# A change to a kernel

A Trainium2 kernel in raw Bass. Each change is traced through the code before it is run; then its result is given, and at the end why.

## The inputs

From the reference program:

~~~python
D_MODEL = 1024
BATCH = 1
SEQ = 2048
DEPTH = 2
DEC_BATCH = 8
DEC_SEQ = 4
PAST_LEN = 4096
PAGE_SIZE = 128
HEAD_DIM = 128
H_A = 4
H_B = 4
H_C = 4
H_D = 4
W_A = H_A * HEAD_DIM
W_B = H_B * HEAD_DIM
W_C = H_C * HEAD_DIM
W_D = H_D * HEAD_DIM
CONV_W = 4
CHUNK = 64
Q_BLOCK = 128
D_BRANCHES = ((128, 1), (512, 4), (2048, 16))
D_WIN_MAX = 2048
RET_DECAY_EXP0 = 5.0
ALIBI_MAX_BIAS = 8.0
FORGET_BIAS_INIT = 3.0
EPS = 1e-6
N_EVEN = (DEPTH + 1) // 2
N_ODD = DEPTH // 2
EVEN_SPLITS = (W_A, W_A, W_A, W_A, H_A, H_A, W_B, W_B, W_B, W_B)
ODD_SPLITS = (W_C, W_C, W_C, W_C, H_C, W_D, W_D, W_D, W_D)
EVEN_IN = 4 * W_A + 2 * H_A + 4 * W_B
ODD_IN = 4 * W_C + H_C + 4 * W_D
kernel_name = 'hybrid_deltanet_retention_fox_dilated_step'
F32 = jnp.float32
~~~

The reference program's inputs, by name, type and shape:

~~~text
x_prompt: float32 [1, 2048, 1024]
x_sample: float32 [8, 4, 1024]
cache_fox_k: float32 [320, 1, 128, 4, 128]
cache_fox_v: float32 [320, 1, 128, 4, 128]
cache_fox_logf: float32 [320, 1, 128, 4]
page_table: int32 [8, 32]
cache_win_k: float32 [1, 8, 2048, 4, 128]
cache_win_v: float32 [1, 8, 2048, 4, 128]
state_delta: float32 [1, 8, 4, 128, 128]
state_delta_conv: float32 [1, 8, 3, 1536]
state_ret: float32 [1, 8, 4, 128, 128]
norm_even: float32 [1, 1024]
w_in_even: float32 [1, 1024, 4104]
conv_w: float32 [1, 4, 1536]
a_log: float32 [1, 4]
dt_bias: float32 [1, 4]
a_norm: float32 [1, 128]
b_norm: float32 [1, 512]
w_out_even: float32 [1, 1024, 1024]
norm_odd: float32 [1, 1024]
w_in_odd: float32 [1, 1024, 4100]
c_q_norm: float32 [1, 128]
c_k_norm: float32 [1, 128]
f_bias: float32 [1, 4]
d_q_norm: float32 [1, 128]
d_k_norm: float32 [1, 128]
w_out_odd: float32 [1, 1024, 1024]
~~~

## The kernel

This version passes the check below. Parts that the changes do not touch are left out, as marked.

~~~python
from contextlib import ExitStack
import numpy as np
import concourse.bass as bass
from concourse import mybir
from concourse.alu_op_type import AluOpType as ALU
F32 = mybir.dt.float32
I32 = mybir.dt.int32
ACT = mybir.ActivationFunctionType
X = mybir.AxisListType.X
P = 128
D_MODEL = 1024
KT = D_MODEL // P
T = 2048
TILES = T // P
B = 8
L = 4
TS = B * L
NT = T + TS
CH = 416
NC = NT // CH
H = 4
HD = H * P
G = 4
PAGE = 128
NPG = 32
NPHYS = 320
WBUF = 2048
WT = 7
# ... lines 29 to 34 left out
def shape_constants():
    i = np.arange(P)
    f = np.float32
    lower = i[:, None] > i[None, :]
    c = {
        "ident": np.eye(P), "ones": np.ones((P, P)),
        "not_lower": np.where(lower, 0, BIG), "not_causal": np.where(lower, BIG, 0),
# ... lines 42 to 44 left out
        c[f"under{2 * s}"] = (i[:, None] // (2 * s) == i[None, :] // (2 * s)) & (i[:, None] // s > i[None, :] // s)
    c["causal_bias"] = np.where(i[None, :] > i[:, None], -BIG, 0)
    c["later"] = lower
    s = np.arange(TS)
    same = s[:, None] // L == s[None, :] // L
    pad = lambda a: np.pad(a, ((0, P - a.shape[0]), (0, 0)))
    c["s_not_lower"] = pad(np.where(same & (s[:, None] > s[None, :]), 0, BIG))
    c["s_not_causal"] = pad(np.where(same & (s[:, None] <= s[None, :]), 0, BIG))
    c["s_last"] = pad(same & (s[None, :] % L == L - 1))
    c["s_prefix"] = pad(same & (s[:, None] <= s[None, :]))
# ... lines 55 to 62 stand in the diff
        n = ((d >= 0) & (d <= 128)).astype(int) + ((d >= 0) & (d <= 512) & (d % 4 == 0)) \
            + ((d >= 0) & (d <= 2048) & (d % 16 == 0))
        return n
    def bias(d, h):
        n = reach(d)
        return np.where(n > 0, np.log(np.maximum(n, 1)) - slope[h] * d, -BIG)
    new = np.stack([np.where(same, bias(s[None, :] - s[:, None], h), -BIG) for h in range(H)], 1)
    c["s_window"] = np.pad(new.reshape(TS, H * TS), ((0, P - TS), (0, 0)))
    rows = window_rows().reshape(WT, P)
    past = np.zeros((P, WT, H, L))
    for h in range(H):
        for q in range(L):
            past[:, :, h, q] = bias(WBUF + q - rows, h).T
    c["window_past"] = past.reshape(P, -1)
    names, cols, at = {}, [], 0
    for k, v in c.items():
        v = np.asarray(v, f)
# ... lines 80 to 82 left out
    pack = np.concatenate(cols, 1)
    m = np.arange(T)
    window = np.stack([bias(i[:, None] + (T - P) - m[None, :], h) for h in range(H)]).astype(f)
    lg = np.log1p(-np.exp2(-5.0 - np.arange(H, dtype=np.float64)))
    ret = np.zeros((H, P, RET), f)
    for h in range(H):
        d = i[None, :] - i[:, None]
        ret[h, :, 0:P] = np.where(d >= 0, np.exp(np.maximum(d, 0) * lg[h]) * SCALE, 0)
        ret[h, :, P:2 * P] = np.exp((i + 1.0) * lg[h])[None, :]
        ret[h, :, 256] = np.exp((P - 1.0 - i) * lg[h]) * SCALE
        ret[h, :, 257] = np.exp(P * lg[h])
        ds = s[None, :] - s[:, None]
        ret[h, :TS, 258:290] = np.where(same & (ds >= 0), np.exp(np.maximum(ds, 0) * lg[h]) * SCALE, 0)
        ret[h, :, 290:322] = np.exp((s % L + 1.0) * lg[h])[None, :]
        ret[h, :TS, 322] = np.exp((L - 1.0 - s % L) * lg[h]) * SCALE
        ret[h, :, 323] = np.exp(L * lg[h])
    reset = np.ones((1, NT), f)
    reset[0, 0:T:P] = 0
    reset[0, T::L] = 0
    return {"c_pack": pack, "c_window": window, "c_ret": ret, "c_reset": reset}, names
RET = 324
def window_rows():
    g = np.arange(96)[:, None] * 16 + np.arange(4)[None, :]
    return np.concatenate([g.reshape(-1), np.arange(1536, 2048)])
# ... lines 107 to 135 left out
def load_tokens(nc, k, io):
    with ExitStack() as c:
# ... lines 138 to 144 left out
        conv_rows = c.enter_context(nc.sbuf_tensor("conv_rows", [28, 3 * HD], F32))
# ... lines 146 to 170 left out
        def _(pe):
            pe.wait_ge(const_loaded, 16)
            pe.wait_ge(rows_loaded, 32)
            for j in range(12):
                last = pe.transpose(k.ps[2][:, j * 28:(j + 1) * 28], conv_rows[:, j * P:(j + 1) * P], k.c("ident")[0:28, 0:28])
            last.then_inc(rows_turned, 1)
            for t in range(TILES + 1):
                n = P if t < TILES else TS
                pe.wait_ge(x_loaded[t % SLOTS], 16 * (t // SLOTS + 1))
                for half, copied in ((0, left_copied), (1, right_copied)):
                    if t >= 1:
                        pe.wait_ge(copied, t)
                    for j in range(4):
                        kk = 4 * half + j
                        last = pe.transpose(k.ps[half][:, j * P:j * P + n], xrow[0:n, t % SLOTS, kk * P:(kk + 1) * P],
                                            k.c("ident")[0:n, 0:n])
# ... lines 187 to 197 left out
        def _(act):
            for t in range(TILES + 1):
                n = P if t < TILES else TS
                act.wait_ge(x_turned, 2 * t + 2)
                act.copy(k.xT[:, 4:8, t * P:t * P + n],
# ... lines 203 to 247 left out
def row_gates_even(nc, k, io):
    with ExitStack() as c:
# ... lines 250 to 255 left out
        rows = c.enter_context(nc.sbuf_tensor("rows", [36, NT], F32))
# ... lines 257 to 262 left out
        def _(sp):
# ... lines 264 to 269 left out
            sp.dma_start(io.scr_g, rows[HI, :]).then_inc(stored, 16)
            sp.wait_ge(stored, 16)
        @block.vector
        def _(dve):
# ... lines 274 to 276 left out
            for n in range(NC):
                dve.wait_ge(row_ready, n + 1)
                dve.tensor_tensor(rows[:, n * CH:(n + 1) * CH], k.ps[n % 2][0:36, 0:CH], k.rstd[0:36, n * CH:(n + 1) * CH],
                                  ALU.mult).then_inc(row_taken, 1)
            dve.wait_ge(a_step, 1)
            dve.tensor_scalar(rows[0:4, :], tmp[0:4, :], 0.5, 0.5, ALU.mult, ALU.add).then_inc(d_step, 1)
            dve.tensor_scalar(tmp2[HI, :], rows[HI, :], k.small[HI, 1:2], 0.0, ALU.add, ALU.max).then_inc(d_step, 1)
# ... lines 284 to 291 left out
            dve.tensor_tensor_scan(rows[HI, :], reset[HI, :], tmp2[HI, :], 0.0, ALU.mult, ALU.add).then_inc(d_step, 1)
# ... lines 293 to 300 left out
        def _(act):
            act.wait_ge(row_taken, NC)
            act.activation(tmp[0:4, :], rows[0:4, :], ACT.Tanh, scale=0.5).then_inc(a_step, 1)
            act.activation(tmp[HI, :], rows[HI, :], ACT.Abs, bias=k.small[HI, 1:2]).then_inc(a_step, 1)
# ... lines 305 to 310 left out
        def _(pe):
# ... lines 312 to 320 left out
            for half in range(2):
                pe.matmul(k.ps[2 + half][:, 0:324], k.c("ones"), k.zero[:, 0:324], start=True, stop=True)
                for t in range(9 * half, 17 if half else 9):
                    m = P if t < TILES else TS
                    a = 36 * (t - 9 * half)
                    last = pe.transpose(k.ps[2 + half][0:m, a:a + 36], rows[:, t * P:t * P + m], k.c("ident")[0:36, 0:36])
                last.then_inc(turned, 1)
    clear(nc, [w_loaded, w_zero, w_scaled, row_ready, row_taken, a_step, d_step, turned, cols_ready, stored])
def head_weights(k, io, branch, col, w_loaded, w_scaled):
# ... lines 330 to 333 left out
    def sync(sp):
        for m in range(4):
            sp.dma_start(k.w[:, :, m * P:(m + 1) * P], wv[:, :, bass.ds(col + offs[m], P)]).then_inc(w_loaded, 16)
# ... lines 337 to 341 left out
def project_head(nc, k, io, c, branch, h, dst):
    sem = lambda n: c.enter_context(nc.semaphore(f"{n}_{branch}"))
    w_loaded, w_scaled, proj_ready, proj_taken = sem("w_loaded"), sem("w_scaled"), sem("proj_ready"), sem("proj_taken")
    if branch in NEXT:
        col = (h + 1) * P + (h + 1) // H * (NEXT[branch] - HD)
# ... lines 347 to 357 left out
    def vector(dve, at):
        m, n = divmod(at, NC)
        dve.wait_ge(proj_ready, at + 1)
        for out, a, b in dst(m, n):
            r = k.rstd[:, n * CH + a:n * CH + b]
            src = k.ps[at % 2][:, a:b]
            if len(out.shape) == 3:
                r = r.rearrange("p (x y) -> p x y", y=L)
                src = src.rearrange("p (x y) -> p x y", y=L)
# ... lines 367 to 373 left out
        last = pe.matmul(k.ps[SUMS + n][:, 0:CH], k.c("ones"), src[:, n * CH:(n + 1) * CH], start=True, stop=True)
# ... lines 375 to 379 left out
class Order:
    def __init__(self, eng, sem):
        self.eng, self.sem, self.n = eng, sem, 0
    def after(self, ins):
        ins.then_inc(self.sem, 1)
        self.n += 1
        self.eng.wait_ge(self.sem, self.n)
def head_A(nc, k, io, h):
    with ExitStack() as c:
        sbuf = lambda n, s: c.enter_context(nc.sbuf_tensor(n, s, F32))[:]
        sem = lambda n: c.enter_context(nc.semaphore(n))
        raw = sbuf("raw", [P, 3, 3 + T + B * 7])
# ... lines 392 to 428 left out
        def _(sp):
            sp.dma_start(g_row, io.scr_g[bass.ds(h, 1), :].broadcast_to([P, NT])).then_inc(s["g_loaded"], 16)
# ... lines 431 to 437 left out
            sp.dma_start(S0, io.state_delta[0, :, bass.ds(h, 1), :, :].rearrange("b o k v -> k (b o) v")).then_inc(s["s_loaded"], 16)
# ... lines 439 to 441 left out
            sp.dma_start(io.out_delta_prompt[0, 0, bass.ds(h, 1)].rearrange("o k v -> (o k) v"), S[:, TILES % 2, :]).then_inc(s["out_stored"], 16)
            sp.wait_ge(s["sn_kept"], 1)
            sp.dma_start(io.out_delta_sample[0, :, bass.ds(h, 1), :, :].rearrange("b o k v -> k (b o) v"), S0).then_inc(s["out_stored"], 16)
            for i in range(2):
                sp.wait_ge(s["post_ready"], i + 1)
                sp.dma_start(io.scr_o[bass.ds(h, 1)].rearrange("o p n -> (o p) n")[:, parts[i]], O[:, parts[i]]).then_inc(s["out_stored"], 16)
# ... lines 448 to 452 left out
        def _(pe):
            def turn_conv(m):
# ... lines 455 to 457 left out
                pe.transpose(k.ps[7][0:27, 0:P], convo, k.c("ident")).then_inc(s["conv_turned"], 1)
# ... lines 459 to 595 left out
        def _(dve):
# ... lines 597 to 667 left out
            for gi, (t0, ng, w) in enumerate(groups):
# ... lines 669 to 695 left out
                def others():
                    kt = lambda ap: v3(ap, P)
# ... lines 698 to 726 left out
                take([cp(NTr, SUM), lambda h2, half: dve.tensor_tensor(part(X0, half), made(SUM, h2, half), hmask("ident", half), ALU.add)])
# ... lines 728 to 770 left out
        def _(act):
            for b in (h, h + H):
                for dst, src in ((io.out_win_k_sample, io.cache_win_k), (io.out_win_v_sample, io.cache_win_v)):
                    act.dma_start(dst[0, bass.ds(b, 1), 0:WBUF - L].rearrange("b (g r) h d -> (b g) (r h d)", g=28),
                                  src[0, bass.ds(b, 1), L:WBUF].rearrange("b (g r) h d -> (b g) (r h d)", g=28)).then_inc(k.windows_shifted, 16)
# ... lines 776 to 809 left out
            def keep_u(tile):
                act.wait_ge(s["u_made"], tile + 1)
                act.copy(u, u_bank).then_inc(s["u_kept"], 1)
            def keep_o(tile):
                act.wait_ge(s["o_made"], tile + 1)
                act.copy(O[:, tile * P:(tile + 1) * P], o_bank).then_inc(s["o_kept"], 1)
# ... lines 816 to 859 left out
            act.copy(u[0:TS, :], k.ps[0][0:TS, 0:P]).then_inc(s["u_kept"], 1)
            act.wait_ge(s["o_made"], TILES + 1)
            act.copy(O[:, T:NT], k.ps[1][:, 0:TS]).then_inc(s["o_kept"], 1)
# ... lines 863 to 868 left out
def head_B(nc, k, io, h):
    with ExitStack() as c:
        sbuf = lambda n, s: c.enter_context(nc.sbuf_tensor(n, s, F32))[:]
# ... lines 872 to 894 left out
        def _(sp):
            sp.dma_start(ret, io.c_ret[bass.ds(h, 1)].rearrange("o p n -> (o p) n")).then_inc(s["ret_loaded"], 16)
            sp.dma_start(R0, io.state_ret[0, :, bass.ds(h, 1), :, :].rearrange("b o k v -> k (b o) v")).then_inc(s["r0_loaded"], 16)
# ... lines 898 to 900 left out
            sp.dma_start(io.out_ret_prompt[0, 0, bass.ds(h, 1)].rearrange("o k v -> (o k) v"), R[:, TILES % 2, :]).then_inc(s["stored_b"], 16)
            sp.wait_ge(s["rn_kept"], 1)
            sp.dma_start(io.out_ret_sample[0, :, bass.ds(h, 1), :, :].rearrange("b o k v -> k (b o) v"), R0).then_inc(s["stored_b"], 16)
            for i in range(2):
                sp.wait_ge(s["post_b"], i + 1)
                sp.dma_start(io.scr_o[bass.ds(h + H, 1)].rearrange("o p n -> (o p) n")[:, parts[i]], O[:, parts[i]]).then_inc(s["stored_b"], 16)
# ... lines 907 to 1043 left out
        def _(act):
# ... lines 1045 to 1054 left out
            for tile in range(TILES + 1):
                n = P if tile < TILES else TS
                act.wait_ge(s["o_made"], tile + 1)
                act.copy(O[:, tile * P:tile * P + n], k.ps[6 + tile % 2][:, 0:n]).then_inc(s["o_kept_b"], 1)
# ... lines 1059 to 1164 left out
def row_gates_odd(nc, k, io):
    with ExitStack() as c:
# ... lines 1167 to 1172 left out
        rows = c.enter_context(nc.sbuf_tensor("frows", [4, NT], F32))
# ... lines 1174 to 1186 left out
        def _(dve):
# ... lines 1188 to 1190 left out
            for n in range(NC):
                dve.wait_ge(row_ready, n + 1)
                dve.tensor_tensor(rows[:, n * CH:(n + 1) * CH], k.ps[n % 2][0:4, 0:CH], k.rstd[0:4, n * CH:(n + 1) * CH],
                                  ALU.mult).then_inc(row_taken, 1)
            dve.wait_ge(a_step, 3)
            dve.tensor_scalar(rows[:, :], rows[:, :], k.small[0:4, 2:3], 0.0, ALU.add, ALU.min).then_inc(d_step, 1)
            dve.wait_ge(d_step, 1)
            dve.tensor_tensor(rows[:, :], rows[:, :], tmp[:, :], ALU.subtract).then_inc(d_step, 1)
            dve.wait_ge(d_step, 2)
            dve.tensor_tensor_scan(tmp[:, 0:T], one[:, :], rows[:, 0:T], 0.0, ALU.mult, ALU.add).then_inc(d_step, 1)
# ... lines 1201 to 1205 left out
        def _(act):
            act.wait_ge(row_taken, NC)
            act.activation(tmp[:, :], rows[:, :], ACT.Abs, bias=k.small[0:4, 2:3]).then_inc(a_step, 1)
# ... lines 1209 to 1213 left out
        def _(pe):
# ... lines 1215 to 1224 left out
            for t in range(TILES + 1):
                m = P if t < TILES else TS
                last = pe.transpose(k.ps[2][0:m, 4 * t:4 * t + 4], rows[:, t * P:t * P + m], k.c("ident")[0:4, 0:4])
            last.then_inc(turned, 1)
    clear(nc, [w_loaded, w_scaled, row_ready, row_taken, a_step, d_step, turned, cols_ready, stored])
def head_attention(nc, k, io, h, branch):
    with ExitStack() as c:
        sbuf = lambda n, s: c.enter_context(nc.sbuf_tensor(f"{n}{branch}", s, F32))[:]
        sem = lambda n: c.enter_context(nc.semaphore(f"{n}_{branch}"))
        fox = branch == "C"
        ktok, vtok = sbuf("ktok", [P, TILES + 1, P]), sbuf("vtok", [P, TILES + 1, P])
        bias = sbuf("bias", [P, T])
        sc = sbuf("sc", [P, 2, T])
        wt = sbuf("wt", [P, 2, G * P])
        otok = sbuf("otok", [P, 2, P])
        qgain = sbuf("qgain", [P, 1])
        cmax, stat = sbuf("cmax", [P, 3, G]), sbuf("stat", [P, 3, 3])
        sq = sc[:, 0:2, :].rearrange("p a n -> p (a n)")[:, 0:NT]
# ... lines 1243 to 1245 left out
        slots = [sc[:, 0, :], sc[:, 1, :], Q[:, 2, 0:T]]
        keep = k.foxs if fox else k.wins
        gq, gk = (k.vec[:, 1:2], k.vec[:, 2:3]) if fox else (k.vec[:, 3:4], k.vec[:, 4:5])
        w_sems, p_sync, p_pool, p_tensor, p_vector = project_head(
            nc, k, io, c, branch, h, lambda m, n: [(Q[:, m, n * CH:(n + 1) * CH], 0, CH)])
        names = ["bias_loaded", "sq_done", "ss_done", "ln_done", "root_done", "normed", "gate_done", "kv_turned", "kv_kept",
                 "scores_made", "scores_kept", "max_ready", "exp_done", "wt_made", "wt_kept_v", "wt_kept_s", "o_made",
# ... lines 1253 to 1255 left out
        kout, vout, ks, vs = ((io.out_fox_k_prompt[0, 0], io.out_fox_v_prompt[0, 0],
                               io.out_fox_k_sample.rearrange("b o l h d -> (b o l) h d"), io.out_fox_v_sample.rearrange("b o l h d -> (b o l) h d"))
                              if fox else (io.out_win_k_prompt[0, 0], io.out_win_v_prompt[0, 0], None, None))
# ... lines 1259 to 1265 left out
        def _(sp):
            src = io.scr_f[bass.ds(h, 1), :].broadcast_to([P, T]) if fox else io.c_window[bass.ds(h, 1)].rearrange("o p n -> (o p) n")
# ... lines 1268 to 1272 left out
            for dst, ap in ((kout, ktok), (vout, vtok)):
                sp.dma_start(dst[:, bass.ds(h, 1), :].rearrange("(t p) o d -> p t (o d)", p=P), ap[:, 0:TILES, :]).then_inc(s["stored"], 16)
            if fox:
                for dst, ap in ((ks, ktok), (vs, vtok)):
                    sp.dma_start(dst[:, bass.ds(h, 1), :].rearrange("t o d -> t (o d)"), ap[0:TS, TILES, :]).then_inc(s["stored"], 16)
            else:
                for dst, ap in ((io.out_win_k_sample, ktok), (io.out_win_v_sample, vtok)):
                    for b in range(B):
                        sp.dma_start(dst[0, b, WBUF - L:WBUF, bass.ds(h, 1), :].rearrange("l o d -> l (o d)"), ap[b * L:(b + 1) * L, TILES, :]).then_inc(s["stored"], 16)
            for a, b in ((0, TILES - 2), (TILES - 2, TILES)):
                sp.wait_ge(s["o_done"], b)
                sp.dma_start(io.scr_o[bass.ds(h + (0 if fox else H), 1)].rearrange("o p n -> (o p) n")[:, a * P:b * P],
                             O[:, a * P:b * P]).then_inc(s["stored"], 16)
            sp.wait_ge(s["stored"], 16 * (2 + (2 if fox else 2 * B) + 2))
# ... lines 1287 to 1290 left out
        def _(pe):
            def turn_kv(g):
# ... lines 1293 to 1296 left out
                for which in range(2):
# ... lines 1298 to 1300 left out
                    for t in ts:
                        w = P if t < TILES else TS
                        last = pe.transpose(k.ps[5 + which][0:w, (t % 4) * P:(t % 4 + 1) * P], Q[:, 1 + which, t * P:t * P + w], k.c("ident"))
# ... lines 1304 to 1316 left out
            def scores(i, ch):
# ... lines 1318 to 1320 left out
                diag = fox and ch == n_chunks[i] - 1
                last = pe.matmul(k.ps[ch][:, 0:n], Q[:, 0, i * P:(i + 1) * P], Q[:, 1, j * P:j * P + n], start=True, stop=not diag)
                if diag:
                    last = pe.matmul(k.ps[ch][:, n - P:n], k.c("ident"), k.c("causal_bias"), start=False, stop=True)
                last.then_inc(s["scores_made"], 1)
            def turn(i, ch):
# ... lines 1327 to 1331 left out
                for jj in range(in_chunk(i, ch)):
                    j = G * ch + jj
                    last = pe.transpose(k.ps[4 + at % 2][:, jj * P:(jj + 1) * P], slots[i % 3][:, j * P:(j + 1) * P], k.c("ident"))
                last.then_inc(s["wt_made"], 1)
            def weigh(i, ch):
                name, count = kept_by(i, ch)
                pe.wait_ge(s[name], count)
                if ch == 0 and i >= 2:
                    pe.wait_ge(s["otok_ready"], i - 1)
                for jj in range(in_chunk(i, ch)):
                    j = G * ch + jj
                    last = pe.matmul(k.ps[6 + i % 2][:, 0:P], wt[:, (first[i] + ch) % 2, jj * P:(jj + 1) * P], vtok[:, j, :],
                                     start=(j == 0), stop=(j == i))
                if ch == n_chunks[i] - 1:
                    last.then_inc(s["o_made"], 1)
            def turn_output(i):
# ... lines 1348 to 1350 left out
                pe.transpose(k.ps[6 + i % 2][:, P:2 * P], otok[:, i % 2, :], k.c("ident")).then_inc(s["o_turned"], 1)
            for i in range(2):
                scores(i, 0)
            for i in range(TILES):
                for step in range(steps(i)):
                    if i + 2 < TILES and step < n_chunks[i + 2]:
                        scores(i + 2, step)
                    if step == 0:
                        pe.wait_ge(s["exp_done"], i + 1)
                    if step < n_chunks[i]:
                        turn(i, step)
                    if 1 <= step <= n_chunks[i]:
                        weigh(i, step - 1)
# ... lines 1364 to 1367 left out
        def _(dve):
# ... lines 1369 to 1387 left out
            for which, src in ((0, Q[:, 0, T:NT]), (1, Q[:, 1, T:NT]), (2, Q[:, 3, T:NT])):
                dve.tensor_copy(keep[:, which, bass.ds(h, 1), :].rearrange("p o t -> p (o t)"), src)
            dve.tensor_copy((k.foxv if fox else k.winv)[:, bass.ds(h, 1), :].rearrange("t o d -> t (o d)"), vtok[0:TS, TILES, :])
            dve.wait_ge(s["bias_loaded"], 16)
            def soften(i, ch):
# ... lines 1393 to 1396 left out
                at = j * P + (0 if fox else T - (i + 1) * P)
                dve.tensor_tensor_reduce(slots[i % 3][:, j * P:j * P + n], k.ps[ch][:, 0:n], bias[:, at:at + n], 1.0, -3e38,
                                         ALU.add, ALU.max, cmax[:, i % 3, ch:ch + 1]).then_inc(s["scores_kept"], 1)
            def maximum(i):
                dve.wait_ge(s["scores_kept"], first[i] + n_chunks[i])
                d.after(dve.tensor_reduce(stat[:, i % 3, 0:1], cmax[:, i % 3, 0:n_chunks[i]], X, ALU.max))
# ... lines 1403 to 1406 left out
            for i in range(TILES + 1):
                for step in range(steps(i) if i < TILES else 3):
# ... lines 1409 to 1415 left out
                    if step == 0 and i:
                        dve.wait_ge(s["exp_done"], i)
# ... lines 1418 to 1429 left out
        def _(act):
# ... lines 1431 to 1439 left out
            def soft(i):
                n = (i + 1) * P
                act.wait_ge(s["max_ready"], i + 1)
                act.activation(slots[i % 3][:, 0:n], slots[i % 3][:, 0:n], ACT.Exp, bias=stat[:, i % 3, 0:1],
                               accum_out=stat[:, i % 3, 1:2]).then_inc(s["exp_done"], 1)
            soft(0)
            for i in range(TILES):
                if i + 1 < TILES:
                    soft(i + 1)
                for ch in range(2, n_chunks[i]):
# ... lines 1450 to 1452 left out
                    act.copy(wt[:, at % 2, 0:n], k.ps[4 + at % 2][:, 0:n]).then_inc(s["wt_kept_s"], 1)
    clear(nc, w_sems + list(s.values()))
def sample_new_scores(nc, k, io):
    with ExitStack() as c:
# ... lines 1457 to 1461 left out
        def _(pe):
            pe.matmul(k.ps[0][0:TS, 0:H], k.c("s_prefix")[0:TS, :], k.logf_cols[0:TS, TILES, :], start=True, stop=True).then_inc(prefix, 1)
            for f, keep in enumerate((k.foxs, k.wins)):
                for hh in range(H):
                    last = pe.matmul(k.ps[1 + f][0:TS, hh * TS:(hh + 1) * TS], keep[:, 1, hh, :], keep[:, 0, hh, :], start=True, stop=True)
                last.then_inc(dot, 1)
        @block.vector
        def _(dve):
            dve.memset(k.sc_all[:, :, :], -BIG)
            dve.memset(k.qpad[:, :, :, :], 0.0)
# ... lines 1472 to 1482 left out
def page_of(k, eng, b, p):
    return eng.value_load(k.pages[0:1, bass.ds(b * NPG + p, 1)], min_val=0, max_val=NPHYS - 1)
def load_first_keys(k, io, sp, b, loaded):
    for p in range(RING):
        page = page_of(k, sp, b, p)
        sp.dma_start(k.kring[:, p, :], io.cache_fox_k[bass.ds(page, 1)].rearrange("n o t h d -> (n o t) (h d)")).then_inc(loaded, 16)
# ... lines 1489 to 1493 left out
            def _(sp):
                load_first_keys(k, io, sp, 0, loaded)
        clear(nc, [loaded])
def sample_attention(nc, k, io, b):
    with ExitStack() as c:
        sbuf = lambda n, s: c.enter_context(nc.sbuf_tensor(n, s, F32))[:]
        sem = lambda n: c.enter_context(nc.semaphore(n))
        ITEMS = NPG + WT
        GR = 4 * H
# ... lines 1503 to 1509 stand in the diff
        lfp = sbuf("lfp", [NPG, PAGE * H])
        lft, pre, later, fbias = [sbuf(n, [P, H * NPG]) for n in ("lft", "pre", "later", "fbias")]
        mx, sm, mrow, mdiag, rs = sbuf("mx", [P, 2, GR]), sbuf("sm", [P, 2, GR]), sbuf("mrow", [GR, 2]), sbuf("mdiag", [GR, 2, GR]), sbuf("rs", [P, 2, GR])
        ov, res = srow, sbuf("res", [P, 2, GR])
        k_loaded = [sem(f"k_loaded{i}") for i in range(RING)]
        VG = 8
# ... lines 1516 to 1522 stand in the diff
        sc = k.sc_all
        kf, vf = io.cache_fox_k.rearrange("n o t h d -> n t (o h d)"), io.cache_fox_v.rearrange("n o t h d -> n t (o h d)")
        lf = io.cache_fox_logf.rearrange("n o t h -> n (o t h)")
        kw, vw = (a[0].rearrange("b r h d -> b r (h d)") for a in (io.cache_win_k, io.cache_win_v))
        by_act = lambda p: p % 2 == 1 or p >= 36
# ... lines 1528 to 1534 stand in the diff
                return src[bass.ds(b, 1), 512 * i:512 * (i + 1), :].rearrange("o (g r) c -> (o g) r c", r=16)[:, 0:4, :]
            return src[bass.ds(b, 1), 1536 + P * (i - 3):1536 + P * (i - 2), :].rearrange("o r c -> (o r) c")
        @block.sync
        def _(sp):
            for p in range(ITEMS):
                if p >= RING:
                    sp.wait_ge(s["k_turned"], p - RING + 1)
                if p < NPG:
                    page = page_of(k, sp, b, p)
                    if p >= RING:
                        sp.dma_start(kring[:, p % RING, :], kf[bass.ds(page, 1)].rearrange("o t c -> (o t) c")).then_inc(k_loaded[p % RING], 16)
                    if p % 2 == 0:
                        sp.dma_start(lfp[p:p + 1, :], lf[bass.ds(page, 1), :]).then_inc(s["lf_loaded"], 16)
                else:
                    sp.dma_start(kring[:, p % RING, :], window_tile(kw, p - NPG)).then_inc(k_loaded[p % RING], 16)
# ... lines 1550 to 1552 left out
        def _(pe):
            def turn_keys(p):
# ... lines 1555 to 1559 left out
                for hh in range(H):
                    last = pe.transpose(k.ps[p % 2][:, hh * P:(hh + 1) * P], kring[:, p % RING, hh * P:(hh + 1) * P], k.c("ident"))
                last.then_inc(s["k_turned"], 1)
            def score(g):
                for p in range(G * g, G * g + in_group(g)):
                    name, count = kept_by(p)
                    pe.wait_ge(s[name], count)
                if g == 0:
                    pe.wait_ge(s["q_ready"], 1)
                if g >= 2:
# ... lines 1570 to 1584 stand in the diff
                pe.transpose(small[f][0:GR, 0:P], mx[:, f, :], k.c("ident")).then_inc(s["max_turned"], 1)
            def spread_maxima(f):
                pe.wait_ge(s["max_diag"], f + 1)
                pe.matmul(small[f][:, P:P + GR], k.c("ones")[0:GR, :], mdiag[:, f, :], start=True, stop=True).then_inc(s["max_made"], 1)
            def output(f):
# ... lines 1590 to 1599 stand in the diff
                    score(p // G - 1)
                if p % G == 3 and p > G:
                    turn_scores(p // G - 1)
                if p == NPG + 2:
                    pe.wait_ge(s["lf_loaded"], 16 * NPG // 2)
                    pe.wait_ge(s["lf_loaded_s"], 16 * NPG // 2)
                    for hh in range(H):
                        last = pe.transpose(k.ps[6][:, hh * NPG:(hh + 1) * NPG], lfp.rearrange("p (t h) -> p h t", h=H)[:, hh, :], k.c("ident")[0:NPG, 0:NPG])
                    last.then_inc(s["lf_turned"], 1)
                if p == NPG + 4:
                    pe.wait_ge(s["later_ready"], 1)
                    pe.matmul(k.ps[7][:, 0:P], k.c("later"), lft, start=True, stop=False)
                    pe.matmul(k.ps[7][:, 0:P], k.c("ones"), later, start=False, stop=True).then_inc(s["fbias_made"], 1)
            score(GROUPS - 1)
            turn_scores(GROUPS - 2)
            turn_maxima(0)
            turn_scores(GROUPS - 1)
            spread_maxima(0)
            pe.wait_ge(s["exp_done"], 1)
# ... lines 1619 to 1635 stand in the diff
            g = p // G
            eng.wait_ge(s["k_turned"], p + 1)
            if g >= 2 and p % G < 2:
                eng.wait_ge(s["rows_made"], g - 1)
            copy(kt[:, g % 2, :, (p % G) * P:(p % G + 1) * P], k.ps[p % 2].rearrange("p (h t) -> p h t", h=H)).then_inc(s[kept], 1)
        @block.vector
        def _(dve):
# ... lines 1643 to 1655 stand in the diff
            p3 = pre.rearrange("p (h n) -> p h n", h=H)
            dve.tensor_tensor(later.rearrange("p (h n) -> p h n", h=H), repeat(p3[:, :, NPG - 1], 2, NPG), p3, ALU.subtract).then_inc(s["later_ready"], 1)
            dve.wait_ge(s["fbias_made"], 1)
            d.after(dve.tensor_copy(fbias, k.ps[7][:, 0:P]))
            def maxima(f):
                dve.tensor_reduce(mx[:, f, :], sc[:, parts[f], :].rearrange("p n g -> p g n"), X, ALU.max).then_inc(s["max_cols"], 1)
            def shift(f):
                dve.wait_ge(s["max_turned"], f + 1)
                d.after(dve.tensor_reduce(mrow[:, f:f + 1], small[f][0:GR, 0:P], X, ALU.max))
                dve.tensor_scalar(mdiag[:, f, :], k.c("ident")[0:GR, 0:GR], mrow[:, f:f + 1], None, ALU.mult).then_inc(s["max_diag"], 1)
                dve.wait_ge(s["max_made"], f + 1)
                n = parts[f].stop - parts[f].start
                dve.tensor_tensor(pr[:, parts[f], :], sc[:, parts[f], :], repeat(small[f][:, P:P + GR], 1, n), ALU.subtract).then_inc(s["shifted"], 1)
# ... lines 1669 to 1681 stand in the diff
            sums(0)
# ... lines 1683 to 1694 stand in the diff
        def _(act):
            def take_scores(g):
                act.wait_ge(s["rows_made"], g + 1)
# ... lines 1698 to 1704 stand in the diff
                    act.dma_start(vslot[p], vf[bass.ds(page, 1)].rearrange("o t c -> (o t) c")).then_inc(v_loaded[p // VG], 16)
                    if p % 2:
                        act.dma_start(lfp[p:p + 1, :], lf[bass.ds(page, 1), :]).then_inc(s["lf_loaded_s"], 16)
                else:
                    act.dma_start(vwin[:, p - NPG, :], window_tile(vw, p - NPG)).then_inc(s["vw_loaded"], 16)
            for p in range(ITEMS):
                if by_act(p):
                    take_keys(act, act.copy, p, "kt_kept_s")
                if p >= 2:
# ... lines 1714 to 1718 left out
            take_scores(GROUPS - 1)
            for f in range(2):
                act.wait_ge(s["shifted"], f + 1)
                act.activation(pr[:, parts[f], :], pr[:, parts[f], :], ACT.Exp).then_inc(s["exp_done"], 1)
# ... lines 1723 to 1731 left out
def write_tokens(nc, k, io):
    with ExitStack() as c:
# ... lines 1734 to 1739 left out
        def _(pe):
            for t in range(TILES + 1):
                n = P if t < TILES else TS
                for half, taken in ((0, left), (1, right)):
                    if t >= 2:
                        pe.wait_ge(taken, t - 1)
                    for j in range(4):
                        last = pe.transpose(k.ps[half + 2 * (t % 2)][0:n, j * P:(j + 1) * P], k.xT[:, 4 * half + j, t * P:t * P + n], k.c("ident"))
# ... lines 1748 to 1757 left out
        def _(act):
            for t in range(TILES + 1):
# ... lines 1760 to 1763 left out
                act.copy(row[0:n, t % SLOTS, 512:1024], k.ps[1 + 2 * (t % 2)][0:n, :]).then_inc(right, 1)
# ... lines 1765 to 1774 left out
def build(nc, io, const_names, stop=99):
    with ExitStack() as c:
        sb = lambda n, s, dt=F32: c.enter_context(nc.sbuf_tensor(n, s, dt))[:]
        k = Chip()
        width = io.c_pack.shape[1]
        k.xT, k.rstd = sb("xT", [P, KT, NT]), sb("rstd", [P, NT])
        k.pack = sb("pack", [P, width])
        k.c = lambda n: k.pack[:, const_names[n][0]:const_names[n][0] + const_names[n][1]]
        k.big = sb("big", [P, 4 * NT + KT * 4 * P + NT])
# ... lines 1784 to 1786 left out
        k.conv_cols, k.cw_head = sb("conv_cols", [P, 12, 28]), sb("cw_head", [P, 3, 4])
        k.gate_cols, k.logf_cols = sb("gate_cols", [P, 2, H, TILES + 1]), sb("logf_cols", [P, TILES + 1, H])
        k.g_even, k.g_odd, k.b_norm = sb("g_even", [P, KT]), sb("g_odd", [P, KT]), sb("b_norm", [P, H])
        k.vec, k.small, k.pages = sb("vec", [P, 5]), sb("small", [36, 4]), sb("pages", [1, B * NPG], I32)
        k.eps, k.one, k.zero = sb("eps", [P, 1]), sb("one", [P, 1]), sb("zero", [P, 324])
        k.ps4 = c.enter_context(nc.psum_tensor("ps0123", [P, 4 * 512], F32))[:]
        k.ps = [k.ps4[:, i * 512:(i + 1) * 512] for i in range(4)]
        k.ps += [c.enter_context(nc.psum_tensor(f"ps{i}", [P, 512], F32))[:] for i in range(4, 8)]
        with nc.semaphore("windows_shifted") as windows_shifted:
# ... lines 1796 to 1813 left out
            if stop > 3:
                output_projection(nc, k, io, 0)
                row_gates_odd(nc, k, io)
                k.foxs, k.wins = sb("foxs", [P, 3, H, TS]), sb("wins", [P, 3, H, TS])
                k.foxv, k.winv = sb("foxv", [TS, H, P]), sb("winv", [TS, H, P])
                k.snew, k.osample = sb("snew", [TS, 2, H, TS]), sb("osample", [P, 2 * H, TS])
            if stop > 4:
                with nc.Fori(0, H) as h:
                    head_attention(nc, k, io, h, "C")
            if stop > 5:
# ... lines 1824 to 1830 stand in the diff
                first_keys(nc, k, io)
                with nc.Fori(0, B) as b:
                    sample_attention(nc, k, io, b)
                store_sample_heads(nc, k, io)
                output_projection(nc, k, io, 1)
            if stop > 3:
                write_tokens(nc, k, io)
            with nc.Block() as block:
                @block.sync
# ... lines 1840 to 1844 left out
_OUTS = [("y_prompt", (1, T, D_MODEL)), ("y_sample", (B, L, D_MODEL)),
         ("fox_k_prompt", (1, 1, T, H, P)), ("fox_v_prompt", (1, 1, T, H, P)), ("fox_logf_prompt", (1, 1, T, H)),
         ("fox_k_sample", (B, 1, L, H, P)), ("fox_v_sample", (B, 1, L, H, P)), ("fox_logf_sample", (B, 1, L, H)),
         ("win_k_prompt", (1, 1, T, H, P)), ("win_v_prompt", (1, 1, T, H, P)),
         ("win_k_sample", (1, B, WBUF, H, P)), ("win_v_sample", (1, B, WBUF, H, P)),
         ("delta_prompt", (1, 1, H, P, P)), ("delta_conv_prompt", (1, 1, 3, 3 * HD)),
         ("delta_sample", (1, B, H, P, P)), ("delta_conv_sample", (1, B, 3, 3 * HD)),
# ... lines 1852 to 1906 left out
def declare(nc, inputs):
    tensors, arrays = {}, {}
    consts, names = shape_constants()
    given = {n: np.ascontiguousarray(inputs[n]) for n in _INS}
# ... lines 1911 to 1928 left out
~~~

## The check

Each version is built for the chip and then run in the instruction-level simulator with its race detector on. The run must end, and the outputs must be finite and agree with the reference within bounds. A version can fail by a data race, a semaphore race, a deadlock, NaN or inf, wrong values, a read of memory that it has not written, or a refusal by the build. The simulator fills memory that was never written with NaN and refuses most reads of bytes that still belong to an earlier tile.

## Change 1, to the kernel above

~~~diff
--- before.py
+++ after.py
@@ -55,8 +55,6 @@
     c["s_bias"] = pad(np.where(same & (s[:, None] <= s[None, :]), 0, -BIG))
     c["s_cols"] = np.broadcast_to((s[None, :] // L == np.arange(B)[:, None]).reshape(1, -1), (P, B * TS))
     c["s_rows"] = pad(s[:, None] // L == np.arange(B)[None, :])
-    r = np.arange(4 * H)
-    c["head_cols"] = pad((r[:, None] // L == np.arange(HD)[None, :] // P))
     c["page_reset"] = np.broadcast_to((np.arange(H * NPG) % NPG != 0)[None, :], (P, H * NPG))
     slope = 2.0 ** (-8.0 * np.arange(1, H + 1) / H)
     def reach(d):
@@ -1503,7 +1501,7 @@
         GROUPS = -(-ITEMS // G)
         FOX_GROUPS = NPG // G
         kring, kt = k.kring, sbuf("kt", [P, 2, H, G * P])
-        srow = sbuf("srow", [GR, 2, G * P])
+        srow = sbuf("srow", [P, 2, G * P])
         vwin = sbuf("vwin", [P, WT, HD])
         vslot = [k.big[:, i * HD:(i + 1) * HD] for i in range(28)] + [k.rstd[:, i * HD:(i + 1) * HD] for i in range(4)]
         pr = sbuf("pr", [P, NPG + 1 + WT + 1, GR])
@@ -1516,7 +1514,7 @@
         v_loaded = [sem(f"v_loaded{i}") for i in range(NPG // VG)]
         names = ["vw_loaded", "lf_loaded", "lf_loaded_s", "k_turned", "kt_kept_v", "kt_kept_s", "rows_made", "rows_kept",
                  "scores_turned", "q_ready", "lf_turned", "later_ready", "fbias_made", "max_cols", "max_turned",
-                 "max_diag", "max_made", "shifted", "exp_done", "sums_ready", "sums_made", "pv_made", "ov_ready", "ot_made",
+                 "max_diag", "max_made", "shifted", "exp_done", "sums_ready", "sums_made", "pv_made", "ov_ready", "ot_made", "scores_taken",
                  "next_keys", "order"]
         s = {n: sem(n) for n in names}
         block = c.enter_context(nc.Block())
@@ -1528,7 +1526,6 @@
         kept_by = lambda p: ("kt_kept_s" if by_act(p) else "kt_kept_v", sum(by_act(x) == by_act(p) for x in range(p + 1)))
         in_group = lambda g: min(G, ITEMS - G * g)
         parts = (slice(0, NPG + 1), slice(NPG + 1, NPG + 2 + WT))
-        scores_at = (k.ps[4], k.ps[5][:, 0:WT * GR])
         small = (k.ps[6], k.ps[7])
         def window_tile(src, i):
             if i < 3:
@@ -1570,15 +1567,15 @@
                     pe.wait_ge(s["rows_kept"], g - 1)
                 n = in_group(g) * P
                 for hh in range(H):
-                    last = pe.matmul(k.ps[2 + g % 2][0:GR, 0:n], k.qpad[:, int(g >= FOX_GROUPS), hh, :], kt[:, g % 2, hh, 0:n],
-                                     start=(hh == 0), stop=(hh == H - 1))
+                    last = pe.matmul(k.ps[2 + g % 2][32 * hh:32 * hh + 32, 0:n], k.qpad[:, int(g >= FOX_GROUPS), hh, :], kt[:, g % 2, hh, 0:n],
+                                     start=True, stop=True)
                 last.then_inc(s["rows_made"], 1)
             def turn_scores(g):
                 pe.wait_ge(s["rows_kept"], g + 1)
-                f = int(g >= FOX_GROUPS)
+                if g >= 2:
+                    pe.wait_ge(s["scores_taken"], g - 1)
                 for i in range(in_group(g)):
-                    at = GR * (G * g + i - NPG * f)
-                    last = pe.transpose(scores_at[f][:, at:at + GR], srow[:, g % 2, i * P:(i + 1) * P], k.c("ident")[0:GR, 0:GR])
+                    last = pe.transpose(k.ps[4 + g % 2][:, i * P:(i + 1) * P], srow[:, g % 2, i * P:(i + 1) * P], k.c("ident"))
                 last.then_inc(s["scores_turned"], 1)
             def turn_maxima(f):
                 pe.wait_ge(s["max_cols"], f + 1)
@@ -1590,10 +1587,12 @@
                 pe.wait_ge(s["sums_ready"], f + 1)
                 pe.matmul(k.ps[2 + f][:, 0:GR], k.c("ones"), sm[:, f, :], start=True, stop=True).then_inc(s["sums_made"], 1)
                 pe.wait_ge(s["ov_ready"], f + 1)
+                pe.transpose(k.ps[4 + f][:, 0:P], ov[:, f, 0:P], k.c("ident")).then_inc(s["ot_made"], 1)
+            def weigh(bank, weights, rows, start, stop):
                 for hh in range(H):
-                    last = pe.matmul(k.ps[4 + f][:, 0:GR], ov[:, f, hh * P:(hh + 1) * P], k.c("ident")[0:GR, 0:GR],
-                                     start=(hh == 0), stop=(hh == H - 1))
-                last.then_inc(s["ot_made"], 1)
+                    last = pe.matmul(bank[32 * hh:32 * hh + L, 0:P], weights[:, L * hh:L * hh + L], rows[:, hh * P:(hh + 1) * P],
+                                     start=start, stop=stop)
+                return last
             for p in range(ITEMS):
                 turn_keys(p)
                 if p % G == 1 and p > G:
@@ -1619,17 +1618,17 @@
             for p in range(NPG):
                 if p % VG == 0:
                     pe.wait_ge(v_loaded[p // VG], 16 * VG)
-                pe.matmul(k.ps[0][0:GR, :], pr[:, p, :], vslot[p], start=(p == 0), stop=False)
+                weigh(k.ps[0], pr[:, p, :], vslot[p], p == 0, False)
                 if p == 6:
                     turn_maxima(1)
                 if p == 12:
                     spread_maxima(1)
-            pe.matmul(k.ps[0][0:GR, :], pr[0:TS, NPG, :], k.foxv.rearrange("t h d -> t (h d)"), start=False, stop=True).then_inc(s["pv_made"], 1)
+            weigh(k.ps[0], pr[0:TS, NPG, :], k.foxv.rearrange("t h d -> t (h d)"), False, True).then_inc(s["pv_made"], 1)
             pe.wait_ge(s["exp_done"], 2)
             pe.wait_ge(s["vw_loaded"], 16 * WT)
             for i in range(WT):
-                pe.matmul(k.ps[1][0:GR, :], pr[:, NPG + 1 + i, :], vwin[:, i, :], start=(i == 0), stop=False)
-            pe.matmul(k.ps[1][0:GR, :], pr[0:TS, NPG + 1 + WT, :], k.winv.rearrange("t h d -> t (h d)"), start=False, stop=True).then_inc(s["pv_made"], 1)
+                weigh(k.ps[1], pr[:, NPG + 1 + i, :], vwin[:, i, :], i == 0, False)
+            weigh(k.ps[1], pr[0:TS, NPG + 1 + WT, :], k.winv.rearrange("t h d -> t (h d)"), False, True).then_inc(s["pv_made"], 1)
             output(0)
             output(1)
         def take_keys(eng, copy, p, kept):
@@ -1643,13 +1642,21 @@
             d = Order(dve, s["order"])
             for f, keep in enumerate((k.foxs, k.wins)):
                 for hh in range(H):
-                    last = dve.tensor_copy(k.qpad[:, f, hh, L * hh:L * hh + L], keep[:, 0, hh, bass.ds(b * L, L)])
+                    last = dve.tensor_copy(k.qpad[:, f, hh, 0:L], keep[:, 0, hh, bass.ds(b * L, L)])
             last.then_inc(s["q_ready"], 1)
             for f, blk in ((0, NPG), (1, NPG + 1 + WT)):
                 dve.tensor_copy(sc[0:TS, blk, :].rearrange("p (h q) -> p h q", h=H), k.snew[:, f, :, bass.ds(b * L, L)])
+            def take_columns(g):
+                f = int(g >= FOX_GROUPS)
+                n, at = in_group(g), G * g + f
+                dve.wait_ge(s["scores_turned"], g + 1)
+                dve.tensor_copy(sc[:, at:at + n, :].rearrange("p n (h q) -> p n h q", h=H),
+                                k.ps[4 + g % 2][:, 0:n * P].rearrange("p (n h c) -> p n h c", n=n, h=H)[:, :, :, 0:L]).then_inc(s["scores_taken"], 1)
             for p in range(ITEMS):
                 if not by_act(p):
                     take_keys(dve, dve.tensor_copy, p, "kt_kept_v")
+                if p % G == 0 and p >= 2 * G:
+                    take_columns(p // G - 2)
             dve.wait_ge(s["lf_turned"], 1)
             d.after(dve.tensor_copy(lft, k.ps[6][:, 0:P]))
             d.after(dve.tensor_tensor_scan(pre, k.c("page_reset"), lft, 0.0, ALU.mult, ALU.add))
@@ -1669,13 +1676,16 @@
             def sums(f):
                 dve.wait_ge(s["exp_done"], f + 1)
                 dve.tensor_reduce(sm[:, f, :], pr[:, parts[f], :].rearrange("p n g -> p g n"), X, ALU.add).then_inc(s["sums_ready"], 1)
-            dve.wait_ge(s["scores_turned"], FOX_GROUPS)
-            d.after(dve.tensor_tensor(sc[:, 0:NPG, :].rearrange("p n (h q) -> p n h q", h=H), scores_at[0].rearrange("p (n h q) -> p n h q", n=NPG, h=H),
+            dve.wait_ge(s["scores_taken"], FOX_GROUPS)
+            fox = sc[:, 0:NPG, :].rearrange("p n (h q) -> p n h q", h=H)
+            d.after(dve.tensor_tensor(fox, fox,
                                       repeat(fbias.rearrange("p (h n) -> p n h", h=H), 3, L), ALU.add))
             maxima(0)
             shift(0)
-            dve.wait_ge(s["scores_turned"], GROUPS)
-            d.after(dve.tensor_tensor(sc[:, NPG + 1:NPG + 1 + WT, :], scores_at[1].rearrange("p (n g) -> p n g", n=WT),
+            take_columns(GROUPS - 2)
+            take_columns(GROUPS - 1)
+            dve.wait_ge(s["scores_taken"], GROUPS)
+            d.after(dve.tensor_tensor(sc[:, NPG + 1:NPG + 1 + WT, :], sc[:, NPG + 1:NPG + 1 + WT, :],
                                       k.c("window_past").rearrange("p (n g) -> p n g", n=WT), ALU.add))
             maxima(1)
             shift(1)
@@ -1683,12 +1693,14 @@
             sums(1)
             for f in range(2):
                 dve.wait_ge(s["pv_made"], f + 1)
-                dve.tensor_tensor(ov[:, f, :], k.ps[f][0:GR, :], k.c("head_cols")[0:GR, :], ALU.mult).then_inc(s["ov_ready"], 1)
+                dve.tensor_copy(ov[:, f, 0:P], k.ps[f][:, 0:P]).then_inc(s["ov_ready"], 1)
             for f, keep in enumerate((k.foxs, k.wins)):
                 dve.wait_ge(s["sums_made"], f + 1)
                 d.after(dve.reciprocal(rs[:, f, :], k.ps[2 + f][:, 0:GR]))
                 dve.wait_ge(s["ot_made"], f + 1)
-                d.after(dve.tensor_tensor(res[:, f, :], k.ps[4 + f][:, 0:GR], rs[:, f, :], ALU.mult))
+                d.after(dve.tensor_tensor(res[:, f, :].rearrange("p (h q) -> p h q", h=H),
+                                          k.ps[4 + f][:, 0:P].rearrange("p (h c) -> p h c", h=H)[:, :, 0:L],
+                                          rs[:, f, :].rearrange("p (h q) -> p h q", h=H), ALU.mult))
                 dve.tensor_tensor(k.osample[:, f * H:(f + 1) * H, bass.ds(b * L, L)], res[:, f, :].rearrange("p (h q) -> p h q", h=H),
                                   keep[:, 2, :, bass.ds(b * L, L)], ALU.mult)
         @block.scalar
@@ -1698,7 +1710,7 @@
                 if g >= 2:
                     act.wait_ge(s["scores_turned"], g - 1)
                 n = in_group(g) * P
-                act.copy(srow[:, g % 2, 0:n], k.ps[2 + g % 2][0:GR, 0:n]).then_inc(s["rows_kept"], 1)
+                act.copy(srow[:, g % 2, 0:n], k.ps[2 + g % 2][:, 0:n]).then_inc(s["rows_kept"], 1)
             def values(p):
                 if p < NPG:
                     page = page_of(k, act, b, p)
@@ -1824,7 +1836,7 @@
                 with nc.Fori(0, H) as h:
                     head_attention(nc, k, io, h, "D")
             if stop > 6:
-                k.qpad = sb("qpad", [P, 2, H, 4 * H])
+                k.qpad = sb("qpad", [P, 2, H, 32])
                 k.sc_all = sb("sc_all", [P, NPG + 1 + WT + 1, 4 * H])
                 k.kring = sb("kring", [P, RING, HD])
                 sample_new_scores(nc, k, io)
~~~

### Trace

1. Hunks in order.
 - Constant `head_cols` and its `r` go (512 columns of the pack).
 - `srow` grows from 16 partitions to 128; `ov` is the same buffer.
 - Semaphore `scores_taken` is added.
 - `scores_at` goes.
 - `score` writes four 32-partition strips of bank 2 or 3.
 - `turn_scores` writes 128-column blocks of bank 4 or 5, with a new wait.
 - `output` transposes `ov[:, f, 0:P]`, and `weigh` makes four matmuls per block.
 - DVE gets `take_columns`, in-place adds on `sc`, a copy for `ov`, and a strided read for `res`.
 - ACT copies 128 partitions into `srow`.
 - `qpad` becomes [P, 2, H, 32].

2. Space. `srow` has the same free size, 2·512·4 = 4096 bytes, which are reserved on every partition whatever the partition count. `qpad` goes from 512 to 1024 bytes per partition, while the pack loses 2048. The net is a shrink. The printed uses of `head_cols` and `scores_at` are all removed; unprinted lines cannot be checked for others. One more semaphore joins `names`, so it sits in `s`; the clearing line is left out.

3. `qpad` contents. DVE writes only `k.qpad[:, f, hh, 0:L]`. Who writes columns 4..31? `dve.memset(k.qpad[:, :, :, :], 0.0)` in `sample_new_scores` covers the whole enlarged buffer before the loop. Every later iteration rewrites only 0:4, so rows 4..31 of each score strip are exact zeros. Nothing there is unwritten.

4. `score(g)`. The output is `k.ps[2 + g % 2][32 * hh:32 * hh + 32, 0:n]`, from `lhsT` of 128×32 and a moving operand of 128×n with n = 512, or 384 for g=9. Does the `start=True` of head 1 harm head 0? The Trainium skill's PSUM page says the zero region is the bank times the quadrants written, and clears bits, not data; each head owns one quadrant. Is a start at partition 96 legal? The TensorE page gives 0/32/64/96 as column tile positions taken from the output's start partition. Any narrower check of the builder is not printed. `last.then_inc` on head 3 is enough, because that page says matmuls complete in program order.

5. `act.copy(srow[:, g % 2, 0:n], k.ps[2 + g % 2][:, 0:n])` reads 128 partitions, all written by the four heads. The slot is reused at g≥2 after `scores_turned >= g-1`, that is, after `turn_scores(g-2)`. Bank reuse in `score` still waits `rows_kept >= g-1`.

6. `turn_scores(g)`. Each transpose gives [128 keys, 128 rows] at i·128; four blocks fill 512 columns, one bank. Column 32h+q is head h, query q. `take_columns` views it as (n, h, c) with c=32 and takes 0:4, into `sc[:, at:at+n]`. For g=0, `at`=0; for g=7, 28..31; for g=8, f=1 and `at`=33..36; for g=9, n=3 and 37..39. Blocks 32 and 40 hold `snew`, untouched. These are the old positions 0..31 and NPG+1..NPG+7. The operands have partition plus three free dims, fp32, with one PSUM input.

7. Does the new ring wait lock up? PE runs `turn_scores(g)` at p=4g+7 for g=0..7 (p=7, 11, ..., 35). DVE runs `take_columns(p//4-2)` at p=8→0, 12→1, ..., 36→7.
 - First trip: g=0 and 1 have no wait. g=2 at PE p=15 needs `scores_taken` 1, from DVE p=8, whose keys PE turned at p=8.
 - Middle: g=5 at PE p=27 needs 4, from take 3 at DVE p=20, which needs `scores_turned` 4, from PE p=19.
 - End of loop: g=7 at PE p=35 needs 6, from take 5 at DVE p=28.
 In each case DVE depends only on earlier PE items.

8. The fbias chain. PE at p=36 waits `later_ready`, which DVE gives after its loop. Before that DVE must pass take 7, which wants `scores_turned` 8, from PE p=35. That comes before p=36. DVE's items 36..38 are `by_act`, so no key copy intervenes. The ACT lines that call `take_scores` inside the loop are left out. Its printed wait for group g needs `turn_scores(g-2)`, whose new need is take g-4 at DVE p=4g-8, well behind.

9. The tail. PE does `turn_scores(8)`, needing 7; `turn_maxima(0)`; `turn_scores(9)`, needing 8; then `spread_maxima(0)`. DVE has 8 taken before `wait_ge(scores_taken, FOX_GROUPS)`, then does `maxima(0)` and `shift(0)`. `shift(0)` wants `max_made` 1, behind `turn_scores(9)`; that needs only 8 takes, plus `rows_kept` 10 from ACT, whose wait is `scores_turned >= 8`. No cycle forms, although takes 8 and 9 come after `shift(0)`. Then takes 8 and 9 wait for 9 and 10, already on their way, and `scores_taken` reaches 10.

10. DVE read after write on `sc`: could the in-place add see stale copies, since the VectorE page denies that the drain makes a same-engine read safe? `dve.wait_ge(s["scores_taken"], FOX_GROUPS)` and the later wait for `GROUPS` close both, and `d.after` orders the adds before `maxima`. The in-place operands have identical patterns.

11. Banks 4 and 5. `turn_scores(g)` writes bank 4+g%2 only after take g-2 has finished reading it, since the increment rides on the copy. Takes of the other parity touch the other bank. `output(f)` writes bank 4+f after `ov_ready`, which follows the wait for 10 takes on DVE. No overlap.

12. `weigh`. M=4 at partitions 32hh..32hh+3, N=128. At p=0 all four heads start, each in its own quadrant, so p=1 head 0 still finds its bits set. p=31 continues, and the `foxv` matmul with K=32 stops. For bank 1, i=0 starts, i=6 continues, `winv` stops. `pr[:, p, 4hh:4hh+4]` with `rows[:, 128hh:...]` is head hh's own product, so the mask `head_cols` is indeed no longer needed. Different column tiles may share a bank; all row tiles begin at 0.

13. The riskiest read: `dve.tensor_copy(ov[:, f, 0:P], k.ps[f][:, 0:P])` covers 128 partitions, but `weigh` writes 16. What lies in partitions 4..31 of each quadrant? `turn_keys` wrote `k.ps[p % 2][:, hh*P:(hh+1)*P]` over all 128 partitions, lastly p=38 in bank 0 and p=37 in bank 1. The PSUM page says cleared bits leave the data. So they are finite stale keys, neither unwritten nor NaN.

14. Do the stale rows spread? The transpose of `ov` puts each row into its own column, so they reach only columns 32h+4..32h+31. `res` reads `[:, :, 0:L]` and pairs (h, q) with `rs` laid out (h q). `ov` overwrites `srow`, whose last PE read was `turn_scores(9)`; DVE passed `scores_turned` 10 in take 9. The `pv_made` increment rides on head 3, the last matmul in order.

15. Weighing. Layout, counts and ring waits agree. The riskiest new access is the 128-partition read of banks 0 and 1, closed by the full-width transposes of `turn_keys`. The remaining doubt is a builder rule on an output at partition 96, or on tiles of M=4, which no printed line shows; the TensorE page allows it. The forecast is that the version passes.

Verdict before the run: it passes the check (chance of passing: 80 in 100).

### Result

The version passed the check. It also gave the right result on a Trainium2 chip.

## Why change 1 passed

A near version deadlocked:

~~~text
DeadlockException: Deadlock detected!
simulate(): machine quiescent with 18 timeline(s) still parked — deadlock:
  Core 0: PE waits for DVE, DVE waits for PE.
  The program has branches, so an instruction said to be still to come may never run.
  Core 0: PE is stuck at I-8700 (Matmult, kernel.py:1610): later_ready (Sem152) is 0 and must be >= 1. DVE I-9047 (TensorTensor, kernel.py:1665) would add 1, but comes 3 instructions after I-9041, where DVE is stuck.
[cut]
~~~

From that version to this one:

~~~diff
--- before.py
+++ after.py
@@ -1658,5 +1658,4 @@
                 if p % G == 0 and p >= 2 * G:
                     take_columns(p // G - 2)
-            take_columns(GROUPS - 2)
             dve.wait_ge(s["lf_turned"], 1)
             d.after(dve.tensor_copy(lft, k.ps[6][:, 0:P]))
@@ -1684,4 +1683,5 @@
             maxima(0)
             shift(0)
+            take_columns(GROUPS - 2)
             take_columns(GROUPS - 1)
             dve.wait_ge(s["scores_taken"], GROUPS)
~~~

The place that decides is where DVE takes group 8. That copy waits on `dve.wait_ge(s["scores_turned"], g + 1)`, here 9, and PE gives the ninth increment in `turn_scores(GROUPS - 2)`, after its whole key loop. Inside that loop, at p = `NPG + 4` = 36, PE stops at `pe.wait_ge(s["later_ready"], 1)`. DVE must therefore issue the `later_ready` subtraction before it waits for group 8.

This version keeps that order: DVE's loop ends with take 7 (needs 8, given by PE at p = 35), then comes the `later` chain, and `take_columns(GROUPS - 2)` stands after `shift(0)`. `shift(0)` needs PE to be past `turn_scores(8)` and `turn_scores(9)`, and of DVE's takes these need only 7 and 8, all from the loop.

The near version put that call directly after the loop. Its message fits: PE is stuck at I-8700 with `later_ready` 0, and DVE at I-9041, three instructions before I-9047, which would raise it. Counting back from the subtraction over the scan and the `lft` copy, I-9041 is likely group 8's copy; the part of the message shown does not name that wait.

The rule is in the code: each engine's program order plus these waits must have no cycle. The chip also gave the right result for this version; the near version on a chip is not run.

The trace in hindsight. Steps 8 and 9 decided it: step 8 puts `later_ready` behind take 7 only, and step 9 notes that "takes 8 and 9 come after `shift(0)`" and shows that neither `turn_scores(8)` nor `turn_scores(9)` needs them. Recounted, the takes at p = 8 to 36, the needs of 7 and 8, and the final 10 all hold. 

Step 2 left the clearing of `scores_taken` and unprinted uses of removed names open, and step 8 left ACT's call places open, all on left-out lines; the pass closes them. It also closes step 15's doubt about outputs at partition 96 and tiles of M=4, on the chip too.

To carry over. When an engine gains ring copies that wait on another engine's late output, check each copy's place against every signal it issues afterwards that the other engine awaits before producing that output.
